# A change to a kernel

A Trainium2 kernel in raw Bass. Each change is traced through the code before it is run; then its result is given, and at the end why.

## The inputs

From the reference program:

~~~python
D_MODEL = 1024
BATCH = 1
SEQ = 512
DEPTH = 1
DEC_BATCH = 8
DEC_SEQ = 8
PAST_LEN = 4096
PAGE_SIZE = 128
D_MIX = D_MODEL
D_CONV = D_MIX // 2
D_POOL = D_MIX - D_CONV
CONV_HEADS = 8
CONV_WIDTH = 31
POOL_WINDOWS = (2, 4, 8, 16)
POOL_GROUPS = len(POOL_WINDOWS)
POOL_GROUP_DIM = D_POOL // POOL_GROUPS
POOL_MAX = max(POOL_WINDOWS)
D_FF = 2816
N_MOD = 9
HALF = 0.5
EPS = 1e-6
kernel_name = "hybrid_conformer_conv_multiscale_pool_decoder_step"
_drawn_inputs = setup_inputs
def setup_inputs(seed: int = 0) -> dict:
    key = jax.random.key(seed)
    ks = jax.random.split(key, 26)
    def nrm(k, shape, scale=1.0):
        return jax.random.normal(k, shape, jnp.float32) * scale
    def gain(k, shape):
        return 1.0 + nrm(k, shape, 0.05)
    return {
        "x_prompt": nrm(ks[0], (BATCH, SEQ, D_MODEL)),
        "x_sample": nrm(ks[1], (DEC_BATCH, DEC_SEQ, D_MODEL)),
        "state_conv": nrm(ks[2], (DEPTH, DEC_BATCH, CONV_WIDTH - 1, D_CONV), 0.5),
        "state_pool": nrm(ks[3], (DEPTH, DEC_BATCH, POOL_MAX - 1, D_POOL)),
        "c_prompt": nrm(ks[4], (BATCH, D_MODEL)),
        "c_sample": nrm(ks[5], (DEC_BATCH, D_MODEL)),
        "w_ada": nrm(ks[6], (DEPTH, D_MODEL, N_MOD * D_MODEL), 0.02),
        "b_ada": nrm(ks[7], (DEPTH, N_MOD * D_MODEL), 0.01),
        "g_ffn1": gain(ks[8], (DEPTH, D_MODEL)),
        "w_ffn1_up": nrm(ks[9], (DEPTH, D_MODEL, 2 * D_FF), D_MODEL ** -0.5),
        "w_ffn1_down": nrm(ks[10], (DEPTH, D_FF, D_MODEL), D_FF ** -0.5),
        "g_mix": gain(ks[11], (DEPTH, D_MODEL)),
        "w_in": nrm(ks[12], (DEPTH, D_MODEL, 2 * D_CONV + D_POOL), D_MODEL ** -0.5),
        "w_dw": nrm(ks[13], (DEPTH, CONV_WIDTH, D_CONV), CONV_WIDTH ** -0.5),
        "b_dw": nrm(ks[14], (DEPTH, D_CONV), 0.01),
        "ln_g": gain(ks[15], (DEPTH, D_CONV)),
        "ln_b": nrm(ks[16], (DEPTH, D_CONV), 0.01),
        "w_pool": nrm(ks[17], (DEPTH, POOL_GROUPS, POOL_GROUP_DIM, POOL_GROUP_DIM), POOL_GROUP_DIM ** -0.5),
        "pool_scale": gain(ks[18], (DEPTH, D_POOL)),
        "w_out": nrm(ks[19], (DEPTH, D_MIX, D_MODEL), D_MIX ** -0.5),
        "g_ffn2": gain(ks[20], (DEPTH, D_MODEL)),
        "w_ffn2_up": nrm(ks[21], (DEPTH, D_MODEL, 2 * D_FF), D_MODEL ** -0.5),
        "w_ffn2_down": nrm(ks[22], (DEPTH, D_FF, D_MODEL), D_FF ** -0.5),
        "g_final": gain(ks[23], (D_MODEL,)),
    }
def setup_inputs(seed=0):
    import zlib
    import numpy as np
    out = dict(_drawn_inputs(seed))
    spreads = {}
    factors = {'b_ada': 3.86,
     'g_ffn1': 5.841,
     'b_dw': 8.0,
     'ln_g': 27.686,
     'ln_b': 200.0,
     'pool_scale': 21.685,
     'g_ffn2': 6.014}
    for name, (base, spread) in spreads.items():
        noise = np.random.default_rng([zlib.crc32(name.encode()), seed]).standard_normal(out[name].shape)
        drawn = base * np.exp(spread * noise) if base else spread * noise
        out[name] = __import__('jax').numpy.asarray(drawn.astype(out[name].dtype))
    for name, factor in factors.items():
        out[name] = (out[name] * factor).astype(out[name].dtype)
    return out
~~~

## The kernel

This version passes the check below. Parts that the changes do not touch are left out, as marked.

~~~python
from contextlib import ExitStack
import concourse.bass as bass
from concourse import mybir
F32 = mybir.dt.float32
F32R = mybir.dt.float32r
ALU = mybir.AluOpType
ACT = mybir.ActivationFunctionType
P = 128
D_MODEL = 1024
SEQ = 512
DEC_BATCH = 8
DEC_SEQ = 8
# ... lines 13 to 22 left out
GROUPS = len(WINDOWS)
# ... lines 24 to 31 left out
FFN_UNITS = sum(FF_PARTS) + len(FF_PARTS) * KD // 2
FFN1 = 0
MIX = FFN1 + FFN_UNITS
GLU = tuple(MIX + n for n in (0, 2, 4, 5))
POOL_IN = tuple(MIX + n for n in (1, 3))
OUT = MIX + len(GLU) + len(POOL_IN)
# ... lines 38 to 88 left out
def plain(u):
    return u - sum(f < u for f in FAST)
# ... lines 91 to 116 left out
def trunk(nc, x_in, w_units, w_ada, w_pool, vectors, conv_state, pool_state,
          y_out, conv_p_out, pool_p_out, conv_s_out, pool_s_out):
    ctx = ExitStack()
    with ctx:
# ... lines 121 to 124 left out
        with nc.sbuf_tensor("h_hi", [P, KH, H_SLOT], F32R) as h_hi, \
                nc.sbuf_tensor("h_lo", [P, KH, H_SLOT], F32R) as h_lo:
            pass
        with nc.sbuf_tensor("ada_hi", [P, KH, H_SLOT], F32) as ada_hi, \
                nc.sbuf_tensor("ada_lo", [P, KH, H_SLOT], F32) as ada_lo:
            pass
        with ExitStack() as under:
# ... lines 132 to 137 left out
            wp_hi = alias("wp_hi", [P, GROUPS * P], F32R)
# ... lines 139 to 150 left out
        with nc.sbuf_tensor("x_hi_plain", [P, X_T1, KH, HALF], F32), \
                nc.sbuf_tensor("conv_s", [P, CONV_CHUNKS, CONV_S], F32) as conv_s, \
                nc.sbuf_tensor("pool_s", [P, GROUPS, POOL_S], F32) as pool_s, \
                nc.sbuf_tensor("sums_c", [P, POOL_P + POOL_S], F32) as sums_c, \
                nc.sbuf_tensor("last_taps", [P, TOKENS], F32) as last_taps:
            pass
        x_hi = sb("x_hi", [P, 7, KH, HALF], F32R)
        with nc.sbuf_tensor("x_lo_plain", [P, X_T1, KH, HALF], F32), \
                nc.sbuf_tensor("pooled_hi", [P, 2, TOKENS], F32R) as pooled_hi, \
                nc.sbuf_tensor("pooled_lo", [P, 2, TOKENS], F32R) as pooled_lo, \
                nc.sbuf_tensor("diag", [P, DIAGONALS, P], F32) as diag, \
                nc.sbuf_tensor("wp_raw", [P, GROUPS * P], F32) as wp_raw:
# ... lines 163 to 221 left out
        vec_in, state_in, wp_in = sem("vec_in"), sem("state_in"), sem("wp_in")
# ... lines 223 to 228 left out
        ada_used, ada_copied, ada_turned = sem("ada_used"), sem("ada_copied"), sem("ada_turned")
# ... lines 230 to 245 left out
        tile_done = (sem("tile_a_done"), sem("tile_b_done"))
# ... lines 247 to 263 left out
        wp_hi_ready, wp_lo_ready = sem("wp_hi_ready"), sem("wp_lo_ready")
# ... lines 265 to 338 left out
        def _(sp):
# ... lines 340 to 362 left out
            load_pairs(2, MIX // 2)
# ... lines 364 to 366 left out
            sp.dma_start(wp_raw[:], w_pool).then_inc(wp_in, 16)
            load_pairs(MIX // 2, OUT // 2 + 1)
            sp.wait_ge(tile_read[0], plain(OUT))
            sp.wait_ge(tile_read[1], plain(OUT))
# ... lines 371 to 390 left out
        def _(pe):
            def ada_products(s, first=0, last=ADA_QUARTERS):
                pe.wait_ge(cond_ready, 1)
                if first == 0:
# ... lines 395 to 397 left out
                    elif s in (3, 4):
                        pe.wait_ge(c11_gate, ups_before(MIX))
# ... lines 400 to 429 left out
            def unit_tile(u, t, kc, block, parts, hidden=None):
                pe.wait_ge(tile_read[t], plain(u))
# ... lines 432 to 435 left out
                mm.then_inc(tile_done[t], 1)
            def last_tile(u, kc, block, parts, n):
                pe.wait_ge(tile_read[1], plain(u))
                hi, lo = parts
                for h in range(2):
# ... lines 441 to 447 left out
                    mm.then_inc((tile_half_done, tile_done[1])[h], 1)
# ... lines 449 to 475 left out
            def unit_chunk(u, k):
                for t in range(2):
                    mm = passes(tiles[t], u % 2, up_block(t, k), x_parts, k, k == 0, k == KD - 1)
                    if k == KD - 1:
                        mm.then_inc(tile_done[t], 1)
            def unit_by_chunk(u, arrive, after=None):
                pe.wait_ge(w_lo_ready, u + 1)
                for t in range(2):
                    pe.wait_ge(tile_read[t], plain(u))
# ... lines 485 to 508 left out
            def banks_free(u):
                pe.wait_ge(tile_read[FAST[u] % 2], plain(u))
# ... lines 511 to 579 left out
            def fillers(n, count):
                pe.wait_ge(tile_read[0], plain((MIX, FFN2)[n - 1]))
# ... lines 582 to 618 left out
            def pool_product(g):
# ... lines 620 to 623 left out
                for n, (w, r) in enumerate(((wp_hi, pooled_hi), (wp_hi, pooled_lo), (wp_lo, pooled_hi))):
# ... lines 625 to 676 left out
            unit_by_chunk(MIX, lambda k: lo_at(1, k), last_products)
            ada_turn(5)
            for u in range(MIX + 1, OUT - 1):
# ... lines 680 to 683 left out
            def conv_batch(b):
                if b == 0:
                    pe.wait_ge(tile_read[1], plain(OUT))
                    pe.wait_ge(tile_read[0], plain(OUT))
# ... lines 688 to 750 left out
        def _(act):
# ... lines 752 to 759 left out
            def ada_load_first(s):
                for q in range(ADA_SLOTS):
                    ada_load(ADA_QUARTERS * s + q)
            def ada_copy(s):
                act.wait_ge(ada_used, ADA_QUARTERS * (s + 1))
                act.wait_ge(ada_turned, copies(s) - 1)
                nc.scalar.activation(ada_rows[:], ada_bank(s)[:, 0:ADA_N], ACT.Copy).then_inc(ada_copied, 1)
            def split_hi(u, first=False):
# ... lines 768 to 771 left out
                elif not first:
                    act.wait_ge(tile_done[1], plain(u) - 1)
                nc.scalar.activation(w_hi[:, side, :], w_raw[:, side, :], ACT.Copy).then_inc(w_hi_ready, 1)
            def split_hi_half(u, t):
# ... lines 776 to 778 left out
                nc.scalar.activation(w_hi[:, 0, cols], w_raw[:, 0, cols], ACT.Copy).then_inc((w_hi_half, w_hi_ready)[t], 1)
            def copy_a21(u):
# ... lines 781 to 784 left out
                nc.scalar.activation(s2_ps, quarter(u, A21), ACT.Copy).then_inc(a21_ready, 1)
            def fast_hi(u, i, source, ready):
                if u - 1 in FAST:
                    act.wait_ge(product_done, PRODUCTS * FAST[u - 1] + i + 1)
                else:
                    act.wait_ge(tile_done[i % 4 // 2], plain(u - 2 if i < 4 else u - 1) + 1)
                if i in (P_A11, P_A12, P_A22):
                    act.wait_ge(w_raw_ready[u % 2], 16 * (u // 2 + 1))
                nc.scalar.activation(slot(w_hi, i), source, ACT.Copy).then_inc(ready, 1)
# ... lines 794 to 811 left out
            def hi_t(f, n, slot_x, raw):
                act.wait_ge(t_sum, 4 * f + n)
                nc.scalar.activation(x_hi[:, slot_x], raw[:], ACT.Copy).then_inc(t_hi_ready, 1)
            def copy_p1(u):
# ... lines 816 to 822 left out
                nc.scalar.activation(p1_of(u), bank_a(u), ACT.Copy).then_inc(p1_copied, 1)
# ... lines 824 to 831 left out
            def scale_c22(u):
# ... lines 833 to 837 left out
                nc.scalar.activation(kept[:, 0:HALF_PROMPT], gate_c22[:, 1, 0:HALF_PROMPT], ACT.Copy,
                                     scale=mod[:, GATE[2 * f], 2 * j + 1, 0:1]).then_inc(c22_scaled, 1)
            def round_hidden(u):
                f, part, i, _ = UNIT_KIND[u]
                act.wait_ge(hidden_ready, ups_before(u) + 1)
                if has_sums(u) and i % 2 == 0:
                    nc.scalar.activation(h_slot(h_hi, i, X_B11), bank_b(u), ACT.Copy).then_inc(h_hi_ready, 1)
                else:
                    nc.scalar.activation(h_pair(h_hi, i), halves(tiles[FAST[u] % 2]), ACT.Copy).then_inc(h_hi_ready, 1)
            def hi_ht(pair, n, x_slot):
                act.wait_ge(ht_sum, 4 * pair + n)
                nc.scalar.activation(h_slot(h_hi, 2 * (pair % PAIRS_OF_PART), x_slot), t1_raw[:, n - 1, :],
                                     ACT.Copy).then_inc(ht_hi_ready, 1)
# ... lines 851 to 871 left out
            def load_table(function):
                act.wait_ge(consts_ready, 1)
                nc.scalar.activation(scrap, eps, function)
# ... lines 875 to 878 left out
            def round_hm(n, c):
# ... lines 880 to 887 left out
                nc.scalar.activation(at_plain(x_hi, c), by_half(hm_raw(n, c)), ACT.Copy).then_inc(hm_hi_ready, 1)
            def plain_gate(u):
                act.wait_ge(tile_done[0], plain(u) + 1)
                nc.scalar.activation(by_half(sil[:]), halves(tile_a), ACT.Silu).then_inc(tile_read[0], 1)
            def plain_round(u, local):
                act.wait_ge(tile_read[1], plain(u) + 1)
                if local == 0:
                    nc.scalar.activation(h_slot(h_hi, 0, X_B11), full[:, 0, 0:HALF], ACT.Copy).then_inc(h_hi_ready, 1)
                else:
                    nc.scalar.activation(h_pair(h_hi, 1), halves(tile_b), ACT.Copy).then_inc(h_hi_ready, 1)
# ... lines 898 to 904 left out
            def window(u, down):
# ... lines 906 to 914 left out
                if u in FIRST_FAST:
                    if f == 0:
                        ada_copy(2)
# ... lines 918 to 938 left out
                    hi_s1(following)
                    hi_s2(following)
                    if is_down(u):
                        scale_c22(u)
                    hi_s3(following)
                    if following + 1 in FAST:
                        copy_a21(following + 1)
                    hi_s4(following)
                else:
                    split_hi_half(down, 1)
            def ffn(f, norm_after):
                up, down = FFNS[f][0][2], FFNS[f][-1][3]
                load_table(ACT.Silu)
                plain_gate(up)
                hi_t(f, 1, X_T1, t1_raw)
                copy_a21(up + 2)
                plain_round(up, 0)
                hi_t(f, 2, X_T2, t2_raw)
                hi_a11(up + 2)
                hi_a12(up + 2)
                hi_s1(up + 2)
                hi_s2(up + 2)
                plain_gate(up + 1)
                hi_t(f, 3, X_T3, t3_raw)
                hi_s3(up + 2)
                copy_a21(up + 3)
                hi_s4(up + 2)
                for u in fast_of(f):
                    if f == 0 and u == FFNS[f][-1][2] + 1:
                        ada_load(ADA_LATE)
                        ada_load(ADA_LATE + 1)
                    window(u, down)
                gate_c12(down - 1)
                round_hidden(down - 1)
                if f == 0:
                    ada_load(ADA_LATE + 2)
                split_hi(down + 1)
                squares(norm_after, down)
            def squares(n, first_unit):
                for i in range(KD // 2):
                    if i == KD // 2 - 1:
                        load_table(ACT.Sqrt)
                    square(n, 2 * i)
                    if n == 1:
                        if i % 2:
                            ada_copy(3 + i // 2)
                        ada_load(ADA_LATE + 2 * i + 3)
                    if i < KD // 2 - 1:
                        square(n, 2 * i + 1)
                    else:
                        last_square(n)
                    if n == 1 and i < KD // 2 - 1:
                        ada_load(ADA_LATE + 2 * i + 4)
                    if first_unit + i + 2 < UNITS and i < KD // 2 - 1:
                        split_hi(first_unit + i + 2)
            def ada_last_quarter(s):
                ada_load(ADA_QUARTERS * s + ADA_QUARTERS - 1)
            act.wait_ge(vec_in, 16)
            act.wait_ge(zeroed, 1)
            nc.scalar.activation(cond[:, :, 0:ROWS], vec[:, V_COND:V_ALL].rearrange("p (k r) -> p k r", r=ROWS),
                                 ACT.Silu).then_inc(cond_ready, 1)
            for c in range(KD):
                square(0, c)
            def first_copy(c):
                act.wait_ge(ada_used, c + 1)
                if c:
                    act.wait_ge(ada_turned, c)
                nc.scalar.activation(ada_rows[:], ada_ps[:, c % 2, 0:2 * P], ACT.Copy).then_inc(ada_copied, 1)
            load_table(ACT.Sqrt)
            act.wait_ge(w_raw_ready[0], 16)
            nc.scalar.activation(w_hi[:, 0, 0:UNIT // 2], w_raw[:, 0, 0:UNIT // 2], ACT.Copy).then_inc(w0_half_ready, 1)
            root(0)
            nc.scalar.activation(w_hi[:, 0, UNIT // 2:], w_raw[:, 0, UNIT // 2:], ACT.Copy).then_inc(w_hi_ready, 1)
            first_copy(0)
            for c in range(1, KD):
                first_copy(c)
                round_hm(0, c - 1)
            act.wait_ge(w_raw_ready[1], 16)
            nc.scalar.activation(w_hi[:, 1, 0:UNIT // 2], w_raw[:, 1, 0:UNIT // 2], ACT.Copy).then_inc(w1_half_ready, 1)
            round_hm(0, KD - 1)
# ... lines 1019 to 1029 stand in the diff
                if c:
                    act.wait_ge(tile_read[1], plain(GLU[c - 1]) + 1)
                nc.scalar.activation(by_half(sil[:]), halves(tile_a), ACT.Sigmoid).then_inc(tile_read[0], 1)
            def pool_input(g):
                u, t = POOL_IN[g // 2], g % 2
                act.wait_ge(pads_ready, 1)
                act.wait_ge(state_in, 32)
                act.wait_ge(tile_done[t], plain(u) + 1)
                nc.scalar.activation(split2(pool_p[:, g, POOL_PAD:]), prompt(tiles[t]), ACT.Copy)
                nc.scalar.activation(split2(pool_s[:, g, POOL_PAD * DEC_BATCH:]), sample(tiles[t]),
                                     ACT.Copy).then_inc(tile_read[t], 1)
            def pool_scale(g):
                w = WINDOWS[g]
                act.wait_ge(window_ready, g + 1)
                if g >= 2:
                    act.wait_ge(pooled_lo_ready, g - 1)
                s = sums[:, g % 2, :]
                m = by_half(mean_in[g % 2])
                nc.scalar.activation(prompt(m), split2(s[:, POOL_PAD:POOL_P]), ACT.Copy, scale=1.0 / w)
                nc.scalar.activation(sample(m), split2(s[:, POOL_P + POOL_PAD * DEC_BATCH:]), ACT.Copy,
                                     scale=1.0 / w).then_inc(scaled_ready, 1)
            def pool_round(g):
                act.wait_ge(pooled_ready, g + 1)
                if g >= 2:
                    act.wait_ge(pmix_done, g - 1)
                nc.scalar.activation(pooled_hi[:, g % 2, :], mean_in[g % 2], ACT.Copy).then_inc(pooled_hi_ready, 1)
            def pmix_read(g):
                act.wait_ge(pmix_done, g + 1)
                if g >= 2:
                    act.wait_ge(pmix_lo_ready, g - 1)
                nc.scalar.activation(by_half(full[:, g % 2, :]), halves(stat_ps), ACT.Copy,
                                     scale=col(V_PSC + g)).then_inc(pmix_full, 1)
            def pmix_round(g):
                act.wait_ge(pmix_full, g + 1)
                if g == 0:
                    act.wait_ge(tile_done[1], plain(OUT))
                nc.scalar.activation(at_plain(x_hi, g), by_half(full[:, g % 2, :]), ACT.Copy).then_inc(pmix_hi_ready, 1)
            def diagonal(n):
                if n < DIAGONALS:
                    act.wait_ge(ident_ready, 1)
                else:
                    act.wait_ge(diag_used, n - DIAGONALS + 1)
                w = V_WDW + LAST * WIDTH + PE_TAP0 + n
                nc.scalar.activation(diag[:, n % DIAGONALS, :], ident[:], ACT.Copy, scale=col(w)).then_inc(diag_ready, 1)
            def diagonals(b):
                for n in range(DIAGONALS * b, min(DIAGONALS * (b + 1), PE_TAPS)):
                    diagonal(n)
            def tap_scale(j):
                k = SEED_TAPS + j
                act.wait_ge(tile_read[1], plain(GLU[LAST]) + 1)
                if j >= 2:
                    act.wait_ge(pool_tap, j - 1)
                t, w = by_half(tap_raw[:, j % 2, :]), col(V_WDW + LAST * WIDTH + k)
                nc.scalar.activation(prompt(t), split2(conv_p[:, LAST, k:k + SEQ]), ACT.Copy, scale=w)
# ... lines 1084 to 1089 stand in the diff
            split_hi(MIX + 3)
            glu_gate(1)
            diagonals(0)
            pool_scale(0)
            pool_round(0)
            split_hi(MIX + 4)
            pool_scale(1)
            pool_input(2)
            pool_round(1)
            pool_input(3)
            split_hi(MIX + 5)
            glu_gate(2)
            pool_scale(2)
            pmix_read(0)
            split_hi(OUT)
            pool_scale(3)
            pool_round(2)
            glu_gate(3)
            load_table(ACT.Sqrt)
            pmix_read(1)
            pool_round(3)
            pmix_round(0)
            pmix_round(1)
            tap_scale(0)
            tap_scale(1)
            pmix_read(2)
            pmix_round(2)
            diagonals(1)
            tap_scale(2)
            tap_scale(3)
            pmix_read(3)
            pmix_round(3)
            tap_scale(4)
            diagonal(10)
            tap_scale(5)
            diagonal(11)
            tap_scale(6)
            diagonal(12)
            diagonal(13)
            tap_scale(7)
            diagonal(14)
            tap_scale(8)
            ada_copy(6)
            diagonal(15)
            tap_scale(9)
            tap_scale(10)
            split_hi(OUT + 1)
            for a in range(ADA_QUARTERS * 8 - 1, ADA_QUARTERS * 8 + 1):
                ada_load(a)
            act.wait_ge(pmix_lo_ready, GROUPS)
            for c in range(CONV_CHUNKS):
                act.wait_ge(ln_centred, c + 1)
                nc.scalar.activation(four[c], v[:, c, :], ACT.Square).then_inc(ln_sq_ready, 1)
            ada_load(ADA_QUARTERS * 8 + 1)
            act.wait_ge(ln_var_mm, 1)
            nc.scalar.activation(rms[:, 0, :], ln_sums_ps, ACT.Sqrt, scale=1.0 / D_CONV, bias=eps).then_inc(ln_std_ready, 1)
            load_table(ACT.Silu)
            def vmix_round(c):
                act.wait_ge(vmix_full, c + 1)
                nc.scalar.activation(at_plain(x_hi, GROUPS + c), by_half(four[c]), ACT.Copy).then_inc(vmix_hi_ready, 1)
            for c in range(CONV_CHUNKS):
                act.wait_ge(ln_scaled, c + 1)
                nc.scalar.activation(four[c], v[:, c, :], ACT.Silu, scale=col(V_LNG + c),
                                     bias=col(V_LNB + c)).then_inc(vmix_full, 1)
                vmix_round(c)
                if c == 0:
                    ada_copy(7)
                    ada_load(ADA_QUARTERS * 8 + 2)
            squares(2, OUT)
            ada_last_quarter(8)
            act.wait_ge(state_out, 16 * 4)
            norm(2, FFN2 + 1)
            ada_copy(8)
            ffn(1, 3)
            for c in Y_POOL:
                nc.scalar.activation(full[:, c % 2, :], x[:, c, :], ACT.Copy, scale=col(V_GF + c)).then_inc(y_scaled, 1)
                if c == Y_POOL[0]:
                    root(3)
            act.wait_ge(r_copy_ready, 1)
            nc.scalar.activation(mean_b, tile_a.rearrange("p h n -> p (h n)")[:, 0:TOKENS], ACT.Copy).then_inc(y_scaled, 1)
        @block.vector
        def _(dve):
# ... lines 1172 to 1254 left out
            def plain_hidden(u, local):
                dve.wait_ge(tile_done[1], plain(u) + 1)
                dve.wait_ge(tile_read[0], plain(u) + 1)
# ... lines 1258 to 1273 left out
            def first_t1(u):
                dve.wait_ge(tile_read[1], plain(u) + 1)
# ... lines 1276 to 1420 left out
            def residual(u, m, t, e, s):
                ps = tiles[t]
                xm = by_half(x[:, m, :]) if isinstance(m, int) else by_half(x[:, bass.ds(m, 1), :].rearrange("p o n -> p (o n)"))
                dve.wait_ge(tile_done[t], plain(u) + 1)
# ... lines 1425 to 1430 left out
            def last_residual(u, n, s):
                m = KD - 1
                for h in range(2):
                    ps, xm = tile_b[:, h, 0:HALF], x[:, m, HALF * h:HALF * (h + 1)]
                    dve.wait_ge(*((tile_half_done, n) if h == 0 else (tile_done[1], plain(u) + 1)))
# ... lines 1436 to 1550 left out
            def glu(c):
# ... lines 1552 to 1555 left out
                dve.wait_ge(tile_read[0], plain(u) + 1)
                dve.wait_ge(tile_done[1], plain(u) + 1)
# ... lines 1558 to 1565 left out
            def conv_start(c):
                win_p, win_s, w = window(c, 0)
                dve.wait_ge(tile_read[1], plain(GLU[c]) + 1)
# ... lines 1569 to 1590 left out
            def last_seeds():
                ps_p, ps_s = split2(seed_prompt_ps), split2(seed_sample_ps)
                dve.wait_ge(tile_read[1], plain(GLU[LAST]) + 1)
# ... lines 1594 to 1656 left out
        def _(pool):
# ... lines 1658 to 1763 left out
            split_lo(MIX, 0)
            hm_lows(1, MIX + 1, whole=True)
            pool.wait_ge(tile_done[1], plain(MIX))
            nc.gpsimd.memset(conv_p[:, :, 0:CONV_PAD], 0.0)
            nc.gpsimd.memset(pool_p[:, :, 0:POOL_PAD], 0.0).then_inc(pads_ready, 1)
            split_lo(MIX + 2, 0)
            pool.wait_ge(wp_hi_ready, 1)
            nc.gpsimd.tensor_tensor(wp_lo[:], wp_raw[:], wp_hi[:].bitcast(F32), ALU.subtract).then_inc(wp_lo_ready, 1)
            def window_sums(g):
                pool.wait_ge(tile_read[g % 2], plain(POOL_IN[g // 2]) + 1)
# ... lines 1774 to 1817 left out
            split_lo(MIX + 3, 1)
# ... lines 1819 to 1821 left out
            split_lo(MIX + 4, 0)
            window_means(1)
            split_lo(MIX + 5, 1)
# ... lines 1825 to 1871 left out
def kernel(**inputs):
# ... lines 1873 to 1879 left out
    mixer_tiles = [None] * (OUT - MIX)
    for c, u in enumerate(GLU):
        mixer_tiles[u - MIX] = (CONV_CHUNKS + c, c)
    for n, u in enumerate(POOL_IN):
        mixer_tiles[u - MIX] = (2 * (CONV_CHUNKS + n), 2 * (CONV_CHUNKS + n) + 1)
# ... lines 1885 to 1926 left out
~~~

## The check

Each version is built for the chip and then run in the instruction-level simulator with its race detector on. The run must end, and the outputs must be finite and agree with the reference within bounds. A version can fail by a data race, a semaphore race, a deadlock, NaN or inf, wrong values, a read of memory that it has not written, or a refusal by the build. The simulator fills memory that was never written with NaN and refuses most reads of bytes that still belong to an earlier tile. The race detector takes semaphore waits and drains, with what follows from them, as order. Queue order serves between TensorE's matmuls and transposes, except in the row-tile case below; on another engine it does not order a compute instruction's write after an earlier compute instruction's read, whatever the distance. It also counts as data races, when nothing orders them, two engines on one PSUM bank and 32-partition quadrant, reads included; two matmuls from different row tiles of one tiling mode into one bank and quadrant; and two Pool instructions in which different Q7 cores both read or both write the same 16 partitions, the cores being counted from each operand's start partition. A wait on an engine's compute instruction covers its earlier compute instructions. Most reads of SBUF or PSUM bytes last written under another tensor's name are refused, padding included.

## Change 1, to the kernel above

~~~diff
--- before.py
+++ after.py
@@ -1019,11 +1019,11 @@
             nc.scalar.activation(w_hi[:, 1, UNIT // 2:], w_raw[:, 1, UNIT // 2:], ACT.Copy).then_inc(w_hi_ready, 1)
             ffn(0, 1)
             norm(1, MIX + 1)
-            ada_copy(5)
-            ada_load_first(6)
+            load_table(ACT.Sigmoid)
             act.wait_ge(wp_in, 16)
             act.wait_ge(tile_done[1], plain(MIX))
             nc.scalar.activation(wp_hi[:], wp_raw[:], ACT.Copy).then_inc(wp_hi_ready, 1)
+            ada_copy(5)
             def glu_gate(c):
                 u = GLU[c]
                 act.wait_ge(tile_done[0], plain(u) + 1)
@@ -1084,6 +1084,7 @@
                 nc.scalar.activation(sample(t), split2(conv_s[:, LAST, DEC_BATCH * k:DEC_BATCH * (k + DEC_SEQ)]),
                                      ACT.Copy, scale=w).then_inc(tap_scaled, 1)
             glu_gate(0)
+            ada_load_first(6)
             split_hi(MIX + 2)
             pool_input(0)
             pool_input(1)
~~~

### Trace

1. Hunk 1 (ACT, after `norm(1, MIX + 1)`): adds `load_table(ACT.Sigmoid)`, touching `scrap`, `eps` and `consts_ready`. It moves `ada_copy(5)` (`ada_bank(5)`, `ada_rows`, `ada_used`, `ada_turned`, `ada_copied`) below the `wp_hi` copy and takes `ada_load_first(6)` out. Hunk 2 puts `ada_load_first(6)` (quarters from 24, one per ada slot) between `glu_gate(0)` and `split_hi(MIX + 2)`.

2. New instruction: `act.wait_ge(consts_ready, 1)` then `activation(scrap, eps, function)`. The kernel calls the same helper for Silu and Sqrt, so the operands are legal and written. `eps` is only read, and sigmoid of it is finite. No printed line reads `scrap`. The next activations are two Copies. The Trainium skill's ScalarE page says copy is filler in every table set, and the back end places a load before any activation that needs one. Sigmoid was already used by `glu_gate`, so no ninth set arises.

3. Does the later `ada_copy(5)` wait for something that now depends on it? Its waits are `ada_used` at ADA_QUARTERS * 6 and `ada_turned` at `copies(5) - 1`. The last products come from `unit_by_chunk(MIX, ..., last_products)`. PE then reaches `ada_turn(5)`, which consumes the copy. Between `norm` and the copy ACT now passes `wp_in` 16 and `tile_done[1] >= plain(MIX)`.

4. The second wait counts only plain units before MIX, all issued by PE ahead of `unit_by_chunk(MIX)`, so `ada_turn(5)` cannot hold it back.

5. `wp_in` comes from SP: `sp.dma_start(wp_raw[:], w_pool)` after `load_pairs(2, MIX // 2)`, which covers units below MIX. Those unit loads need FFN1 progress, already behind ACT at `norm(1, ...)`. Lines 364 to 366, just before the DMA, are left out and may hold a wait. `wp_raw` shares its bytes with the upper slots of the x_lo region, beyond `x_lo_plain`, so the expected gate is FFN1's end. No printed line ties it to `ada_copied`.

6. Does Pool block PE's MIX on `wp_hi_ready`? Pool runs `split_lo(MIX, 0)` and `hm_lows(1, MIX + 1, whole=True)` before `pool.wait_ge(wp_hi_ready, 1)`. MIX's low parts are therefore produced first. Between them stands `split_lo(MIX + 2, 0)`. If it needs `split_hi(MIX + 2)`, ACT reaches that after `wp_hi`, `ada_copy(5)` and `glu_gate(0)`, none of which waits on Pool's later work. That ring stays open.

7. `ada_copy(5)` to `glu_gate(0)`: PE finishes MIX before `ada_turn(5)`, so `tile_done[0] >= plain(MIX) + 1` arrives. The copy itself is still ahead of `glu_gate(0)` on ACT, releasing `ada_turn(5)` and then MIX + 1.

8. Quarter loads for s = 6: could PE want them before MIX ends? ACT now issues them only after MIX's tile 0 is done. A product with s = 6 inside `last_products` would hang. The body is left out, yet PE turns 5 only after MIX, and in the old order these loads already followed `ada_used` 24, the completion of s = 5. The name and that order point to s = 5 only. Products in units MIX + 1 onward merely arrive later.

9. WAR on the ada slots: the old order had `ada_used` at 24 before the loads, through `ada_copy(5)`. It still has it, since the copy remains earlier on ACT. Hence all products reading quarters up to 23 are finished before the DMA overwrites a slot, and slot semaphores keep the same load order.

10. Lost cover: a wait on `wp_hi_ready` used to include the read of `ada_bank(5)` and the write of `ada_rows`; now it does not. The waiter is Pool's `wp_lo` subtraction and, behind it, PE's pool products. Pool cannot touch PSUM and has no printed use of `ada_rows`. PE passes `ada_turn(5)` first, whose partner is `ada_copied`. The only loss is one that another semaphore supplies.

11. Bank collision: is `ada_bank(5)` read while PE writes it? The copy starts after `ada_used` 24, as before, and PE's next use of turned data needs `ada_copied`. PE could already be running MIX chunks beside the copy in the old order with no semaphore between, so the delay adds no unordered pair there.

12. `wp_hi` against `h_hi` readers: both original waits stand directly before the write. The removed predecessor `ada_copy(5)` also gave `ada_used` 24, but PE completion of everything before MIX comes from `tile_done[1]`, and Pool's reads of FFN1 `h_hi` fed those very matmuls through the low parts.

13. Weighing: no fault is established. The riskiest new access is the delayed load of quarter 24 into its slot, closed by `act.wait_ge(ada_used, ADA_QUARTERS * (s + 1))` in `ada_copy(5)`. The residual risk is a hang through the unseen SP wait or the body of `last_products`. The forecast is a pass.

Verdict before the run: it passes the check (chance of passing: 87 in 100).

### Result

The version failed with a data race.

~~~text
RaceCondition: Single-core race (core 0)
WRITE(wp_hi) without proper synchronization with prior op READ(ada_hi) which is PE instruction #3210, but this WRITE is only synchronized with PE instructions through #3142.
Prior Instruction I-3960 :  PE Matmult out=[dt.float32@ada_ps_set+98816:[[1024, 32], [1, 256]]] in=[dt.float32@ada_hi_set+7936:[[8192, 128], [1, 256]], dt.float32@cond_set+160:[[256, 128], [1, 32]]] start_tensor_calc=False stop_tensor_calc=False tile_size=(128, 32) tile_position=(0, 96)  update:S[ada_used]++1
Current Instruction I-9746 : ACT Activation wait:S[tile_b_done]>=6 out=[dt.float32r@wp_hi_set:[[512, 128], [1, 512]]] in=[dt.float32@wp_raw_set:[[512, 128], [1, 512]], 0, 1, 0] func=ActivationFunctionType.Copy  update:S[wp_hi_ready]++1
~~~

## Trying a fix

The message's earlier access is PE matmul #3210, which reads `ada_hi` and increments `ada_used`. The later one is ACT's `wp_hi` copy, whose `tile_b_done>=6` is `tile_done[1] >= plain(MIX)`; the write is synchronized with PE only through #3142. The product comes after the last plain tile before MIX, likely in `last_products`. Before the change, `ada_copy(5)` waited for `ada_used` at `ADA_QUARTERS * (5 + 1)` ahead of the `wp_hi` copy. Moving it below, together with `ada_load_first(6)`, removed that order. Step 12 wrongly replaced the product count with `tile_done[1]`. ACT can wait for the full s = 5 count before writing. A direct wait does this and leaves the `ada_copy(5)` move intact. It also restores the order for Pool's `wp_lo` write through `wp_hi_ready`; the delayed loads still follow `ada_copy(5)`.

~~~diff
--- before.py
+++ after.py
@@ -1022,4 +1022,5 @@
             load_table(ACT.Sigmoid)
             act.wait_ge(wp_in, 16)
+            act.wait_ge(ada_used, ADA_QUARTERS * 6)
             act.wait_ge(tile_done[1], plain(MIX))
             nc.scalar.activation(wp_hi[:], wp_raw[:], ACT.Copy).then_inc(wp_hi_ready, 1)
~~~

The count covers every product through s = 5, including #3210, before `wp_hi` is written. The old order waited for the same count at this point, without the s = 6 loads, so no new ring is expected. `wp_lo` inherits the order. What remains is a fault hidden by the first: the later `ada_load_first(6)` could meet an unseen consumer or slot rule. That risk looks small. Chance of passing: 90 in 100.

The patched version passed the check.

The run confirms that the added wait cures the fault in the simulator's check; the patched version was not run on a chip. It keeps every part of the change and gives up only a `wp_hi` copy that starts before the s = 5 products are complete. `ada_copy(5)` now repeats a met wait. The try guessed at `last_products` and, with `wp_lo`, at a left-out allocation: no run tested whether `wp_lo` needs that order.

## Why change 1 failed

The deciding rule, which the Trainium skill's architecture page states, is that engines run in parallel and are ordered only by semaphores. The write and the read belong to two engines and to two names over the same bytes. Before the change, the wait inside `ada_copy(5)` stood ahead of the write and protected those bytes. A chip could overwrite product operands too. No run shows wrong values there.

The trace in hindsight. Step 12 went wrong. It tested `wp_hi` "against `h_hi` readers" and noticed that the moved copy "also gave `ada_used` 24", but never asked who reads the `ada_hi` bytes beneath `wp_hi`. Step 8 had already placed s = 5 products in `last_products`, inside MIX, which a count reached before MIX cannot cover. The printed allocation scopes and `ada_copy`'s wait together pointed to the lost order, though the exact offsets are left out. Step 13 then named the wrong access as the riskiest: it chose the load of quarter 24, which `ada_copy(5)` still guards, and not the `wp_hi` write that had lost that guard.

Step 10 looked only at waiters on `wp_hi_ready`, downstream, and called the loss harmless; the wait removed from in front of the write was the one that mattered. The 24 in steps 1, 8, 9, 11, 12 and 13 rests on `ADA_QUARTERS`, whose value is not printed.

The hang left as residual risk in steps 5 and 13 did not occur in the patched version, which keeps the `wp_in` wait and the late loads.

To carry over. When a call containing a semaphore wait moves below a write on the same engine, list every tensor that shares the written bytes and check that the waits still ahead of the write cover each one's last reads and writes. A count reached before a unit begins does not cover products issued inside that unit.
